# A change to a kernel

A Trainium2 kernel in Tile for eight cores. Each change is traced through the code before it is run; then its result is given, and at the end why.

## The inputs

From the reference program:

~~~python
D_MODEL = 2048
BATCH = 1
SEQ = 256
DEPTH = 1
GRID_W = 64
CTX_LEN = 256
D_MIX = D_MODEL
HEAD_DIM = 128
D_ATTN = D_MIX // 2
N_Q_HEADS = D_ATTN // HEAD_DIM
N_KV_HEADS = 2
Q_PER_KV = N_Q_HEADS // N_KV_HEADS
D_KV = N_KV_HEADS * HEAD_DIM
WINDOW = 128
BLOCK = 128
D_GMLP = D_MIX // 4
N_GMLP_HEADS = D_GMLP // HEAD_DIM
GMLP_CHUNK = 128
D_CONV = D_MIX - D_ATTN - D_GMLP
CONV_WIDTH = 31
Q_END = D_ATTN
K_END = Q_END + D_KV
V_END = K_END + D_KV
G_END = V_END + 2 * D_GMLP
D_IN = G_END + 2 * D_CONV
N_EXPERTS = 16
N_EXPERT_GROUPS = 4
EXPERTS_PER_GROUP = N_EXPERTS // N_EXPERT_GROUPS
TOP_K = 2
D_EXPERT = 1024
ROPE_THETA = 10000.0
EPS = 1e-6
NEG_INF = -1e30
kernel_name = 'hybrid_parallel_heads_dit_block'
_drawn_inputs = setup_float32
def setup_float32(seed: int = 0) -> dict:
    key = jax.random.key(0)
    ks = jax.random.split(key, 26)
    f32 = jnp.float32
    D = D_MODEL
    def nrm(k, shape, s):
        return jax.random.normal(k, shape, f32) * s
    return {
        'x': nrm(ks[0], (BATCH, SEQ, D), 1.0),
        'c': nrm(ks[1], (BATCH, D), 1.0),
        'ctx': nrm(ks[2], (BATCH, CTX_LEN, D), 1.0),
        'c_ctx': nrm(ks[3], (D,), 1.0),
        'w_mod': nrm(ks[4], (DEPTH, D, 6 * D), 0.5 * D ** -0.5),
        'b_mod': nrm(ks[5], (DEPTH, 6 * D), 0.02),
        'norm_mix_g': 1.0 + nrm(ks[6], (DEPTH, D), 0.02),
        'norm_ffn_g': 1.0 + nrm(ks[7], (DEPTH, D), 0.02),
        'w_in': nrm(ks[8], (DEPTH, D, D_IN), D ** -0.5),
        'w_out': nrm(ks[9], (DEPTH, D_MIX, D), D_MIX ** -0.5),
        'q_norm_g': 1.0 + nrm(ks[10], (DEPTH, HEAD_DIM), 0.02),
        'k_norm_g': 1.0 + nrm(ks[11], (DEPTH, HEAD_DIM), 0.02),
        'attn_sink': nrm(ks[12], (DEPTH, N_Q_HEADS), 0.5),
        'gmlp_ln_g': 1.0 + nrm(ks[13], (DEPTH, D_GMLP), 0.02),
        'gmlp_ln_b': nrm(ks[14], (DEPTH, D_GMLP), 0.02),
        'gmlp_w_s': nrm(ks[15], (DEPTH, N_GMLP_HEADS, GMLP_CHUNK, GMLP_CHUNK), GMLP_CHUNK ** -0.5),
        'gmlp_b_s': 1.0 + nrm(ks[16], (DEPTH, N_GMLP_HEADS, GMLP_CHUNK), 0.02),
        'conv_w': nrm(ks[17], (DEPTH, CONV_WIDTH, D_CONV), CONV_WIDTH ** -0.5),
        'conv_b': nrm(ks[18], (DEPTH, D_CONV), 0.02),
        'conv_ln_g': 1.0 + nrm(ks[19], (DEPTH, D_CONV), 0.02),
        'conv_ln_b': nrm(ks[20], (DEPTH, D_CONV), 0.02),
        'w_router': nrm(ks[21], (D, N_EXPERTS), D ** -0.5),
        'router_bias': nrm(ks[22], (N_EXPERTS,), 0.01),
        'w_gate': nrm(ks[23], (DEPTH, N_EXPERTS, D, D_EXPERT), D ** -0.5),
        'w_up': nrm(ks[24], (DEPTH, N_EXPERTS, D, D_EXPERT), D ** -0.5),
        'w_down': nrm(ks[25], (DEPTH, N_EXPERTS, D_EXPERT, D), D_EXPERT ** -0.5),
    }
def setup_float32(seed=0):
    import zlib
    import numpy as np
    out = dict(_drawn_inputs(seed))
    spreads = {}
    factors = {'norm_mix_g': 5.218,
     'q_norm_g': 24.207,
     'k_norm_g': 25.789,
     'attn_sink': 8.0,
     'gmlp_ln_g': 33.024,
     'gmlp_ln_b': 34.322,
     'gmlp_b_s': 32.171,
     'conv_b': 64.0,
     'conv_ln_g': 200.0,
     'conv_ln_b': 64.0,
     'norm_ffn_g': 8.0,
     'router_bias': 7.804}
    for name, (base, spread) in spreads.items():
        noise = np.random.default_rng([zlib.crc32(name.encode()), seed]).standard_normal(out[name].shape)
        drawn = base * np.exp(spread * noise) if base else spread * noise
        out[name] = __import__('jax').numpy.asarray(drawn.astype(out[name].dtype))
    for name, factor in factors.items():
        out[name] = (out[name] * factor).astype(out[name].dtype)
    return out
def setup_inputs():
    return {k: jnp.asarray(v).astype(jnp.bfloat16) for k, v in setup_float32(0).items()}
~~~

## The kernel

This version passes the check below. Parts that the changes do not touch are left out, as marked.

~~~python
from contextlib import ExitStack
import numpy as np
import ml_dtypes
from concourse import mybir
import concourse.bass as bass
BF = mybir.dt.bfloat16
F32 = mybir.dt.float32
ACT = mybir.ActivationFunctionType
ALU = mybir.AluOpType
AX = mybir.AxisListType
C8 = ("core_a", "core_b", "hbm")
GROUPS = [list(range(8))]
KB = 1024
EPS = 1e-6
def input_shard_spec():
    return {
        "w_in": (None, C8, None),
        "w_out": (None, None, C8),
        "w_gate": (None, C8, None, None),
        "w_up": (None, C8, None, None),
        "w_down": (None, C8, None, None),
        "gmlp_w_s": (None, ("core_a", "core_b"), None, None),
# ... lines 23 to 34 left out
def _tables():
# ... lines 36 to 49 left out
    iota = np.tile(i[None, :], (128, 1))
    id64 = np.concatenate([np.eye(64), np.eye(64)], 0)
    b = np.concatenate([np.eye(128), m0, m1, tri, iota, id64], 1).astype(ml_dtypes.bfloat16)
    sel = np.zeros((4, 256), np.float32)
    sel[0, :128] = sel[2, :128] = 1
# ... lines 55 to 62 left out
def kernel(tc, ins, outs):
    nc = tc.nc
    V, S, T, G, SP = nc.vector, nc.scalar, nc.tensor, nc.gpsimd, nc.sync
# ... lines 66 to 74 left out
    with tc.sbuf_pool(name="big", bufs=1) as big, tc.sbuf_pool(name="sm", bufs=1) as sm, \
            tc.psum_pool(name="ps", bufs=1) as pp:
        def at(shape, dt, name, off_kb):
            return big.tile(shape, dt, name=name, offset=int(off_kb * KB), tag=name)
        def st(shape, dt, name, tag=None):
            return sm.tile(shape, dt, name=name, tag=tag or name)
        def P(i, name, dt=F32):
            return pp.tile([128, 512 if dt == F32 else 1024], dt, name=name, tag=f"b{i}")
        def ag(out_t, in_ap, rep, name):
            with tc.collective(replica_groups=GROUPS, shared_outs=[out_t[:]], sems=1) as cc:
                (r,) = cc.sems
                inc = cc.remote_dma_broadcast_einops(out_t[:], in_ap, remote_sem=r, **rep)
                cc.wait_inc(r, inc, acquire=[out_t[:]])
        def dep(a, b):
            tc.add_manual_dep(a.ins, b.ins.name, mybir.DependencyInfo(
                mybir.DependencyClass.Sync, mybir.DependencyReason.DATA))
        AGK = dict(repeat="R p f -> S p R f")
        rowA = at([128, 2, 1280], BF, "rowA", 0)
        rowB = at([128, 2, 2304], BF, "rowB", 5)
        wiv = ins["w_in"][0, :, :].rearrange("(p j) c -> p j c", j=2)
        order = []
        def spq(**kw):
            d = SP.dma_start(**kw)
            if order:
                tc.add_manual_dep(d.ins, order[-1].ins.name, mybir.DependencyInfo(
                    mybir.DependencyClass.NoSync, mybir.DependencyReason.DATA))
            order.append(d)
            return d
        wmv = ins["w_mod"][0, :, :].rearrange("(r p j) (m c) -> p r j m c", r=8, j=2, m=6)
        def load_wm(m, off):
            t = at([128, 8, 2, 256], BF, f"wm{m}", off)
            for j in range(2):
                spq(out=t[:, :, j, :], in_=wmv[:, :, j, m, bass.ds(pid * 256, 256)])
            return t
        wm = {}
        wm[1] = load_wm(1, 14)
        wm[0] = load_wm(0, 22)
        vec = st([24, 256], BF, "vec")
        apid = S.partition_id()
        S.dma_start(out=vec[8:16, :], in_=ins["c"][0, :].rearrange("(r c) -> r c", r=8))
        S.dma_start(out=vec[16:24, :], in_=ins["c_ctx"][:].rearrange("(r c) -> r c", r=8))
        S.dma_start(out=vec[0:6, :], in_=ins["b_mod"][0, :].rearrange("(m c) -> m c", m=6)[:, bass.ds(apid * 256, 256)])
        S.dma_start(out=vec[6:7, :], in_=ins["norm_mix_g"][:, :])
        S.dma_start(out=vec[7:8, :], in_=ins["norm_ffn_g"][:, :])
        cb = st([128, 704], BF, "cb")
        S.dma_start(out=cb[:], in_=cb_d[:, :])
        cf = st([128, 768], F32, "cf")
        identb, mk0, mk1, tri, iota = (cb[:, 128 * i:128 * i + 128] for i in range(5))
        id64 = cb[:, 640:704]
        identf, swapf = cf[:, 0:128], cf[:, 128:256]
        cosT, sinT = cf[:, 256:512], cf[:, 512:768]
        SP.dma_start(out=rowA[:], in_=wiv[:, :, 0:1280])
        xt = at([128, 4, 2048], BF, "xt", 64)
        for tb in range(2):
            SP.dma_start(out=xt[:, tb, :], in_=ins["x"][0, 128 * tb:128 * tb + 128, :])
        cvec = st([37, 128], BF, "cvec")
        for d in range(2):
            sl = slice(64 * d, 64 * d + 64)
            SP.dma_start(out=cvec[0:31, sl], in_=ins["conv_w"][0, :, :])
            SP.dma_start(out=cvec[31:32, sl], in_=ins["conv_b"][:, :])
            SP.dma_start(out=cvec[32:33, sl], in_=ins["conv_ln_g"][:, :])
            SP.dma_start(out=cvec[33:34, sl], in_=ins["conv_ln_b"][:, :])
        SP.dma_start(out=cvec[34:35, :], in_=ins["q_norm_g"][:, :])
        SP.dma_start(out=cvec[35:36, :], in_=ins["k_norm_g"][:, :])
        SP.dma_start(out=cvec[36:37, :], in_=ins["k_norm_g"][:, :])
        gmr = st([128, 4, 128], BF, "gmr")
        rowB_dma = spq(out=rowB[:], in_=wiv[:, :, 1280:3584])
        ctx_dma = [spq(out=xt[:, 2 + tb, :], in_=ins["ctx"][0, 128 * tb:128 * tb + 128, :]) for tb in range(2)]
        spq(out=gmr[:, 2, :], in_=ins["gmlp_w_s"][0, 0, :, :])
        spq(out=cf[:], in_=cf_d[:, :])
        spq(out=gmr[:, 0, 0:64], in_=ins["gmlp_ln_g"][:, :].to_broadcast([128, 64]))
        spq(out=gmr[:, 0, 64:128], in_=ins["gmlp_ln_b"][:, :].to_broadcast([128, 64]))
        spq(out=gmr[:, 1, :], in_=ins["gmlp_b_s"][0, :, :].to_broadcast([128, 128]))
        spq(out=gmr[:, 3, 0:1], in_=ins["attn_sink"][:, :].to_broadcast([128, 1]))
        spq(out=gmr[:, 3, 16:32], in_=ins["router_bias"][:].unsqueeze(0).to_broadcast([128, 16]))
        stA = at([128, 8, 2, 256], BF, "stA", 32)
        stB = at([128, 8, 2, 384], BF, "stB", 40)
        def cpy(eng, stg, dst0, w, src0, per_dest):
            rv = rowA[:] if src0 < 1280 else rowB[:]
            src0 -= 0 if src0 < 1280 else 1280
            cp = eng.copy if eng is S else eng.tensor_copy
            for j in range(2):
                if per_dest:
                    cp(stg[:, :, j, dst0:dst0 + w], rv[:, j, src0:src0 + 8 * w].rearrange("p (s c) -> p s c", c=w))
                else:
                    for g in range(2):
                        cp(stg[:, 4 * g:4 * g + 4, j, dst0:dst0 + w],
                           rv[:, j, src0 + 128 * g:src0 + 128 * g + 128].unsqueeze(1).to_broadcast([128, 4, 128]))
        WA = at([128, 16, 256], BF, "WA", 128)
        WB = at([128, 16, 384], BF, "WB", 136)
        def a2a(dst, src):
            with tc.collective(replica_groups=GROUPS, shared_outs=[dst], sems=1) as cc:
                (r_,) = cc.sems
                inc = cc.remote_dma_broadcast_einops(dst, src, remote_sem=r_, rearrange="R p S c -> S p R c")
                cc.wait_inc(r_, inc, acquire=[dst])
        es = ExitStack()
        es.enter_context(tc.manual_schedule(engines={
            mybir.EngineType.PE, mybir.EngineType.DVE, mybir.EngineType.Activation, mybir.EngineType.Pool}))
        ones = st([128, 128], F32, "ones")
        V.memset(ones[:], 1.0)
        nhalf = st([128, 8], F32, "nhalf")
        G.memset(nhalf[:], -0.5)
        def rsq(a):
            G.tensor_tensor(a, a, nhalf[:, 0:a.shape[1]], ALU.pow)
        onesb = st([128, 128], BF, "onesb")
        V.memset(onesb[:], 1.0)
        pv = P(0, "pv", BF)
        for j in range(2):
            T.transpose(pv[:, 32 * j:32 * j + 24], vec[:, j::2], identb[0:24, 0:24])
        vT = st([128, 2, 24], F32, "vT")
        V.tensor_copy(vT[:], pv[:, 0:64].rearrange("p (j e) -> p j e", j=2)[:, :, 0:24])
        th = st([128, 2, 16], F32, "th")
        act(th[:], vT[:, :, 8:24], ACT.Tanh, scale=0.5)
        sc = st([128, 2, 16], F32, "sc")
        stt(sc[:], th[:], 1.0, vT[:, :, 8:24], ALU.add, ALU.mult)
        cm = st([128, 8, 2, 4], BF, "cm")
        for w in range(2):
            src = sc[:, :, 8 * w:8 * w + 8].rearrange("p j r -> p r j")
            ts(cm[:, :, :, w], src, 0.5, None, ALU.mult)
            stt(cm[:, :, :, 2 + w], src, 0.5, cm[:, :, :, w], ALU.mult, ALU.subtract)
        modf = st([128, 6, 2, 2], F32, "modf")
        def mod_mm(ms, bank):
            pm = P(bank, "pm")
            for m in ms:
                for j in range(2):
                    o = (m * 2 + j) * 4
                    for kt in (*range(0, 16, 2), *range(1, 16, 2)):
                        mm(pm[:, o:o + 4], lhsT=wm[m][:, kt // 2, kt % 2, j::2], rhs=cm[:, kt // 2, kt % 2, :],
                           start=(kt == 0), stop=(kt == 15))
            return pm
        def mod_ev(pm, ms):
            m0, m1 = min(ms), max(ms) + 1
            v = pm[:, 0:48].rearrange("p (m j f) -> p m j f", m=6, j=2)
            lo = st([128, 6, 2, 2], F32, "modlo")
            V.tensor_copy(lo[:, m0:m1], v[:, m0:m1, :, 2:4])
            tt(modf[:, m0:m1], v[:, m0:m1, :, 0:2], lo[:, m0:m1], ALU.add)
            bm = vT[:, :, m0:m1].rearrange("p j m -> p m j").unsqueeze(3).to_broadcast([128, m1 - m0, 2, 2])
            tt(modf[:, m0:m1], modf[:, m0:m1], bm, ALU.add)
        def warm(bank, n, lhs):
            pw = P(bank, "pw")
            for _ in range(n):
                mm(pw[0:lhs.shape[1], :], lhsT=lhs, rhs=cb[:, 128:640], start=True, stop=True)
        pm01 = mod_mm([0, 1], 5)
        mod_ev(pm01, [0, 1])
        e1s = st([128, 2, 4], F32, "e1s")
        gmix = vT[:, :, 6:7].to_broadcast([128, 2, 2])
        stt(e1s[:, :, 0::2], modf[:, 1], 1.0, gmix, ALU.add, ALU.mult)
        e1r = st([128, 8, 8], F32, "e1r")
        V.tensor_copy(e1s[:, :, 1::2], modf[:, 0])
        ag(e1r, e1s[:].rearrange("p a b -> p (a b)"), AGK, "e1")
        ev = e1r[:].rearrange("p r (j f) -> p (r j) f", j=2)
        cpy(V, stA, 0, 128, 0, True)
        cpy(V, stA, 128, 128, 1024, False)
        st_done = V.memset(ones[0:1, 0:1], 1.0)
        dep(rowB_dma, st_done)
        for d_ in ctx_dma:
            tc.add_manual_dep(d_.ins, rowB_dma.ins.name, mybir.DependencyInfo(
                mybir.DependencyClass.NoSync, mybir.DependencyReason.DATA))
        a2a(WA[:].rearrange("p (r j) c -> p r (j c)", j=2), stA[:].rearrange("p s j c -> p s (j c)"))
        xT = at([128, 16, 512], BF, "xT", 80)
        def xq(w, q, bank):
            px = P(bank, "px", BF)
            pv4 = px[:].rearrange("p (k b t) -> p k b t", k=4, b=2)
            for k in range(4):
                kt = 4 * q + k
                for b in range(2):
                    T.transpose(pv4[:, k, b, :], xt[:, 2 * w + b, 256 * (kt // 2) + kt % 2:256 * (kt // 2) + 256:2], identb)
            return px
        def xc(w, q, px):
            dst = xT[:, 4 * q:4 * q + 4, 256 * w:256 * w + 256]
            src = px[:].rearrange("p (k t) -> p k t", k=4)
            if q % 2:
                V.tensor_copy(dst, src)
            else:
                S.copy(dst, src)
        shm = st([128, 16, 4], BF, "shm")
        for q in range(4):
            xc(0, q, xq(0, q, 2 + q % 2))
        V.tensor_copy(shm[:, :, 0:2], ev[:, :, 1::2])
        tt(shm[:, :, 2:4], ev[:, :, 1::2], shm[:, :, 0:2], ALU.subtract)
        pcv = P(6, "pcv", BF)
        T.transpose(pcv[:, 0:37], cvec[:], identb[0:37, 0:37])
        nhi = at([128, 16, 512], BF, "nhi", 96)
        nlo = at([128, 16, 512], BF, "nlo", 112)
        def nhi_(w, kt):
            c = slice(256 * w, 256 * w + 256)
            act(nhi[:, kt, c], xT[:, kt, c], ACT.Copy, scale=ev[:, kt, 2 * w:2 * w + 1])
        onpool = ((4, 6, 8, 10, 12, 14), (3, 6, 9, 12, 15))
        def nlo_(w, kt):
            c = slice(256 * w, 256 * w + 256)
            a = ev[:, kt, 2 * w:2 * w + 1]
            if kt in onpool[w]:
                tp = at([128, 256], F32, f"ntmp{w}{kt}", (168, 10)[w] + onpool[w].index(kt) % 2)
                G.tensor_scalar(tp[:], xT[:, kt, c], a, None, ALU.mult)
                G.tensor_tensor(nlo[:, kt, c], tp[:], nhi[:, kt, c], ALU.subtract)
            else:
                return stt(nlo[:, kt, c], xT[:, kt, c], a, nhi[:, kt, c], ALU.mult, ALU.subtract)
        for kt in range(16):
            nhi_(0, kt)
        for kt in (0, 1, 2, 3, 4, 6, 5, 8, 7, 10):
            nlo_(0, kt)
        cpy(V, stB, 0, 64, 1536, True)
        cpy(V, stB, 64, 64, 2560, True)
        cpy(V, stB, 128, 128, 1280, False)
        cpy(V, stB, 256, 64, 2048, True)
        cpy(V, stB, 320, 64, 3072, True)
        a2a(WB[:].rearrange("p (r j) c -> p r (j c)", j=2), stB[:].rearrange("p s j c -> p s (j c)"))
        for kt in (12, 14, 9, 11, 13, 15):
            go = nlo_(0, kt)
        n0 = len(order)
        for m, o in ((3, 14), (4, 22), (2, 0), (5, 32)):
            wm[m] = load_wm(m, o)
        dep(order[n0], go)
        wo = at([128, 16, 256], BF, "wo", 148)
        wov = ins["w_out"][0, :, :]
        wr = st([128, 2, 16], BF, "wr")
        selt = st([4, 256], F32, "selt")
        ownm = st([128, 2, 16], F32, "ownm")
        iwt = st([128, 20], F32, "iwt")
        xown = st([128, 2, 256], BF, "xown")
        spq(out=selt[:], in_=sel_d[:, :])
        spq(out=wo[:, 0:8, :], in_=wov[0:1024, :].rearrange("(c p) f -> p c f", p=128))
        spq(out=wr[:], in_=ins["w_router"][:, :].rearrange("(p j) e -> p j e", j=2))
        spq(out=wo[0:64, 8:16, :], in_=wov[1024:1536, :].rearrange("(c p) f -> p c f", p=64))
        spq(out=ownm[:].rearrange("p a b -> p (a b)"), in_=own_d[bass.ds(pid, 1), :].to_broadcast([128, 32]))
        spq(out=iwt[:], in_=iw_d[:, :].to_broadcast([128, 20]))
        spq(out=wo[64:128, 8:16, :], in_=wov[1536:2048, :].rearrange("(c p) f -> p c f", p=64))
        spq(out=xown[:], in_=ins["x"][0, :, :].rearrange("(b p) c -> p b c", p=128)[:, :, bass.ds(pid * 256, 256)])
        gv_ = ins["w_gate"][0, :, :, :].rearrange("e (r p j) c -> e p r j c", r=8, j=2)
        uv_ = ins["w_up"][0, :, :, :].rearrange("e (r p j) c -> e p r j c", r=8, j=2)
        dv_ = ins["w_down"][0, :, :, :].rearrange("e (h p) c -> e p h c", p=128)
        chain, gate = [], []
        def pre(d, first):
            if len(chain) >= 2:
                dep(d, chain[-2])
            else:
                gate[:] = first or gate
                for x_ in gate:
                    dep(d, x_)
            chain.append(d)
        def load_gu(v, e, off, nm, first=(), qs=slice(0, 4)):
            tl = []
            for q in range(4)[qs]:
                t = at([128, 2, 2, 1024], BF, f"{nm}{e}{q}", off + 8 * q)
                pre(SP.dma_start(out=t[:], in_=v[e, :, 2 * q:2 * q + 2]), first)
                tl.append(t)
            return tl
        def load_dn(e, off, first=()):
            tl = []
            for q in range(4):
                t = at([128, 2, 2048], BF, f"dn{e}{q}", off + 8 * q)
                pre(SP.dma_start(out=t[:], in_=dv_[e, :, 2 * q:2 * q + 2, :]), first)
                tl.append(t)
            return tl
        zq, zk, mB = P(0, "zq"), P(1, "zk"), P(7, "mB")
        shc = st([128, 5, 2], F32, "shc")
        shs = st([128, 5, 4], F32, "shs")
        BL = ((WA, 0), (WA, 128), (WB, 0), (WB, 256), (WB, 128))
        def shifts(bs):
            for b in bs:
                w_, c0 = BL[b]
                for kt in range(16):
                    mm(mB[:, 4 * b:4 * b + 4], lhsT=w_[:, kt, c0:c0 + 128], rhs=shm[:, kt, :], start=(kt == 0), stop=(kt == 15))
            b0, b1 = bs[0], bs[-1] + 1
            V.tensor_copy(shs[:, b0:b1].rearrange("p a b -> p (a b)"), mB[:, 4 * b0:4 * b1])
            tt(shc[:, b0:b1], shs[:, b0:b1, 0:2], shs[:, b0:b1, 2:4], ALU.add)
        for kt in range(16):
            for i, n in enumerate((nhi, nlo)):
                fl = dict(start=(kt == 0 and i == 0), stop=(kt == 15 and i == 1))
                mm(zq[:, 0:256], lhsT=WA[:, kt, 0:128], rhs=n[:, kt, 0:256], **fl)
                mm(zk[:, 0:256], lhsT=WA[:, kt, 128:256], rhs=n[:, kt, 0:256], **fl)
        ss = st([128, 4], F32, "ss")
        rst = st([128, 4], F32, "rst")
        dgs = [None, None]
        prb = P(4, "prb")
        rb = st([128, 512], F32, "rb")
        def tnorm1(w, tbs):
            junk = at([128, 2048], BF, f"junk{tbs[0]}", (164, 44)[w])
            for tb in tbs:
                act(junk[:], xt[:, tb, :], ACT.Square, accum_out=ss[:, tb:tb + 1])
        def trst(w):
            c = slice(2 * w, 2 * w + 2)
            ts(rst[:, c], ss[:, c], 1.0 / 2048, EPS, ALU.mult, ALU.add)
            rsq(rst[:, c])
        def tnorm2(w):
            dgs[w] = at([128, 2, 128], F32, f"dg{w}", (170, 167)[w])
            for tb in (2 * w, 2 * w + 1):
                ts(dgs[w][:, tb - 2 * w, :], identf, rst[:, tb:tb + 1], None, ALU.mult)
        def tnorm3(w):
            c = slice(2 * w, 2 * w + 2)
            o = slice(256 * w, 256 * w + 256)
            mm(prb[:, o], lhsT=ones[:], rhs=dgs[w][:].rearrange("p a b -> p (a b)"), start=True, stop=True)
            S.copy(rb[:, o], prb[:, o])
        cvT = st([128, 37], F32, "cvT")
        gq = st([128, 1], F32, "gq")
        V.tensor_copy(cvT[:], pcv[:, 0:37])
        ts(gq[:], cvT[:, 34:35], float(128 ** -0.5), None, ALU.mult)
        shifts((0, 1))
        tnorm1(0, (0, 1))
        trst(0)
        diag = at([128, 16, 128], BF, "diag", 156)
        ypad = st([128, 288], BF, "ypad")
        G.memset(ypad[:], 0.0)
        tnorm2(0)
        yq = at([128, 256], F32, "yq", 164)
        yk = at([128, 512], F32, "yk", 165)
        sq = st([128, 256], F32, "sq")
        sk = st([128, 512], F32, "sk", tag="f2k")
        rqk = st([128, 6], F32, "rqk")
        dgk = at([128, 4, 128], F32, "dgk", 12)
        def kstat(cols, nm):
            n = len(cols)
            for i, (src, tb) in enumerate(cols):
                mm(mB[:, 400 + nm + i:401 + nm + i], lhsT=src[:, 128 * tb:128 * tb + 128], rhs=ones[:, 0:1], start=True, stop=True)
            ts(rqk[:, nm:nm + n], mB[:, 400 + nm:400 + nm + n], 1.0 / 128, EPS, ALU.mult, ALU.add)
            rsq(rqk[:, nm:nm + n])
        zg, zc, zgv = P(2, "zg"), P(3, "zc"), P(5, "zgv")
        h = slice(64, 128)
        def zcol(dst, c0, kts=range(16)):
            for kt in kts:
                for i, n in enumerate((nhi, nlo)):
                    mm(dst[:, 0:256], lhsT=WB[:, kt, c0:c0 + 128], rhs=n[:, kt, 0:256],
                       start=(kt == 0 and i == 0), stop=(kt == 15 and i == 1))
        def half(kts):
            for kt in kts:
                nhi_(1, kt)
        def half2(kts):
            for kt in kts:
                nlo_(1, kt)
        xc(1, 0, xq(1, 0, 5))
        zcol(zc, 256, range(0, 4))
        tnorm3(0)
        xc(1, 1, xq(1, 1, 6))
        half(range(0, 4))
        zcol(zc, 256, range(4, 8))
        tt(yq[:], zq[:, 0:256], rb[:, 0:256], ALU.mult)
        tt(yk[:, 0:256], zk[:, 0:256], rb[:, 0:256], ALU.mult)
        xc(1, 2, xq(1, 2, 2))
        half2(range(0, 4))
        half(range(4, 8))
        zcol(zc, 256, range(8, 12))
        xc(1, 3, xq(1, 3, 5))
        half2(range(4, 8))
        half(range(8, 12))
        zcol(zc, 256, range(12, 16))
        shifts((2, 3, 4))
        uca = st([128, 256], F32, "uca")
        cg = st([128, 256], F32, "cg")
        tt(cg[h], zc[h, 0:256], rb[h, 0:256], ALU.mult)
        ts(cg[h], cg[h], shc[h, 3, 0:1], None, ALU.add)
        tnorm1(1, (2,))
        act(cg[h], cg[h], ACT.Tanh, scale=0.5)
        for kt in range(12, 16):
            nhi_(1, kt)
        for kt in range(8, 16):
            nlo_(1, kt)
        G.memset(diag[:], 0.0)
        G.tensor_tensor(diag[:, :, 64:128], id64.unsqueeze(1).to_broadcast([128, 16, 64]),
                        cvT[:, 0:31:2].unsqueeze(2).to_broadcast([128, 16, 64]), ALU.mult)
        G.tensor_tensor(diag[:, 0:15, 0:64], id64.unsqueeze(1).to_broadcast([128, 15, 64]),
                        cvT[:, 1:31:2].unsqueeze(2).to_broadcast([128, 15, 64]), ALU.mult)
        act(sq[:], yq[:], ACT.Square, bias=shc[:, 0, 0:1])
        act(sk[:, 0:256], yk[:, 0:256], ACT.Square, bias=shc[:, 1, 0:1])
        tnorm1(1, (3,))
        for kt in range(16):
            for i, n in enumerate((nhi, nlo)):
                mm(zk[:, 256:512], lhsT=WA[:, kt, 128:256], rhs=n[:, kt, 256:512],
                   start=(kt == 0 and i == 0), stop=(kt == 15 and i == 1))
        ts(yq[:], yq[:], shc[:, 0, 0:1], gq[:], ALU.add, ALU.mult)
        ts(yk[:, 0:256], yk[:, 0:256], shc[:, 1, 0:1], cvT[:, 35:36], ALU.add, ALU.mult)
        psw = P(0, "psw")
        mm(psw[:, 0:256], lhsT=swapf, rhs=yq[:], start=True, stop=True)
        mm(psw[:, 256:512], lhsT=swapf, rhs=yk[:, 0:256], start=True, stop=True)
        zcol(zg, 0, range(8))
        dgv = st([128, 3, 128], F32, "dgv", tag="gmf")
        ts(dgv[0:64, 2, 0:64], identf[0:64, 0:64], shc[0:64, 3, 0:1], None, ALU.mult)
        trst(1)
        tmp = at([128, 512], F32, "tmp", 8)
        tt(tmp[:, 0:256], psw[:, 0:256], sinT, ALU.mult)
        tt(yq[:], yq[:], cosT, ALU.mult)
        tnorm2(1)
        tnorm3(1)
        zcol(zg, 0, range(8, 16))
        tt(tmp[:, 256:512], psw[:, 256:512], sinT, ALU.mult)
        tt(yk[:, 0:256], yk[:, 0:256], cosT, ALU.mult)
        tt(yk[:, 256:512], zk[:, 256:512], rb[:, 256:512], ALU.mult)
        act(sk[:, 256:512], yk[:, 256:512], ACT.Square, bias=shc[:, 1, 1:2])
        tt(yq[:], yq[:], tmp[:, 0:256], ALU.add)
        tt(yk[:, 0:256], yk[:, 0:256], tmp[:, 256:512], ALU.add)
        for w in range(2):
            ts(dgv[:, w, :], identf, shc[:, 4, w:w + 1], None, ALU.mult)
        tt(uca[:], zg[:, 0:256], rb[:, 0:256], ALU.mult)
        ts(uca[:], uca[:], shc[:, 2, 0:1], None, ALU.add)
        stt(uca[h], cg[h], 1.0, uca[h], ALU.add, ALU.mult)
        hi64 = st([128, 256], BF, "hi64")
        ts(hi64[h], uca[h], 0.5, None, ALU.mult)
        stt(ypad[h, 15:271], uca[h], 0.5, hi64[h], ALU.mult, ALU.subtract)
        V.tensor_copy(ypad[0:64, 15:271], hi64[h])
        pm34 = mod_mm([3, 4], 6)
        kstat([(sq, 0), (sq, 1), (sk, 0), (sk, 1), (sk, 2), (sk, 3)], 0)
        ts(yk[:, 256:512], yk[:, 256:512], shc[:, 1, 1:2], cvT[:, 35:36], ALU.add, ALU.mult)
        pcn = P(3, "pcn")
        for k in range(16):
            mm(pcn[:, 0:257], lhsT=diag[:, k, :], rhs=ypad[:, 2 * k:2 * k + 257], start=(k == 0), stop=(k == 15))
        mod_ev(pm34, [3, 4])
        e1bs = st([128, 2, 2], F32, "e1bs")
        stt(e1bs[:, :, 0:1], modf[:, 4, :, 0:1], 1.0, vT[:, :, 7:8], ALU.add, ALU.mult)
        V.tensor_copy(e1bs[:, :, 1:2], modf[:, 3, :, 0:1])
        e2s = st([128, 12], F32, "e2s")
        V.tensor_copy(e2s[:, 8:12], e1bs[:].rearrange("p a b -> p (a b)"))
        for tb in range(4):
            ts(dgk[:, tb, :], identf, rqk[:, 2 + tb:3 + tb], None, ALU.mult)
        mm(mB[:, 320:384], lhsT=ones[0:64, :], rhs=dgv[0:64, 2, 0:64], start=True, stop=True)
        mm(mB[:, 64:320], lhsT=ones[:], rhs=dgv[:, 0:2].rearrange("p a b -> p (a b)"), start=True, stop=True)
        for tb in range(2):
            for kt in range(16):
                for i, n in enumerate((nhi, nlo)):
                    mm(zgv[:, 64 * tb:64 * tb + 64], lhsT=n[:, kt, 128 * tb:128 * tb + 128], rhs=WB[:, kt, 256:320],
                       start=(kt == 0 and i == 0), stop=(kt == 15 and i == 1))
        yc = st([128, 2, 256], F32, "yc")
        V.tensor_copy(yc[h, 1, :], pcn[0:64, 1:257])
        stt(yc[h, 0, :], pcn[h, 0:256], cvT[h, 31:32], yc[h, 1, :], ALU.add, ALU.add)
        act(yc[h, 1, :], yc[h, 0, :], ACT.Square)
        svb = st([128, 384], F32, "svb")
        V.tensor_copy(svb[:, 0:320], mB[:, 64:384])
        pkr = P(2, "pkr")
        mm(pkr[:], lhsT=ones[:], rhs=dgk[:].rearrange("p a b -> p (a b)"), start=True, stop=True)
        sinkc = st([128, 1], F32, "sinkc")
        G.tensor_copy(sinkc[:], gmr[:, 3, 0:1])
        rbias = st([128, 16], F32, "rbias")
        G.tensor_copy(rbias[:], gmr[:, 3, 16:32])
        vg = st([128, 2, 64], F32, "vg")
        for tb in range(2):
            stt(vg[:, tb, :], zgv[:, 64 * tb:64 * tb + 64], rst[:, tb:tb + 1], svb[:, 256:320], ALU.mult, ALU.add)
        act(vg[:], vg[:], ACT.Gelu_apprx_tanh)
        act(uca[0:64, :], uca[0:64, :], ACT.Gelu_apprx_tanh)
        for tb in range(2):
            for w in range(2):
                i = 408 + 2 * tb + w
                mm(mB[:, i:i + 1], lhsT=yc[h, w, 128 * tb:128 * tb + 128], rhs=ones[h, 0:1], start=True, stop=True)
        V.tensor_copy(e2s[:, 4:8], mB[:, 408:412])
        vsq = st([128, 2, 64], F32, "vsq", tag="cg")
        tt(vsq[:], vg[:], vg[:], ALU.mult)
        e2v = e2s[:, 0:4].rearrange("p (t w) -> p t w", w=2)
        V.tensor_reduce(e2v[:, :, 0], vg[:], AX.X, ALU.add)
        V.tensor_reduce(e2v[:, :, 1], vsq[:], AX.X, ALU.add)
        e2r = st([128, 8, 12], F32, "e2r")
        ag(e2r, e2s[:], AGK, "e2")
        wrf = st([128, 2, 16], F32, "wrf")
        G.tensor_copy(wrf[:], wr[:])
        wr2 = st([128, 2, 16], F32, "wr2")
        e4s = st([128, 50], F32, "e4s")
        shreps = []
        shrp = st([128, 2, 128], F32, "shrp", tag="sq")
        for j in range(2):
            G.tensor_scalar(wr2[:, j, :], wrf[:, j, :], e1bs[:, j, 0:1], None, ALU.mult)
            shrep = shrp[:, j, :]
            G.tensor_scalar(shrep, ones[:], e1bs[:, j, 1:2], None, ALU.mult)
            shreps.append(shrep)
        gs = e2r[:, :, 8:12].rearrange("p r (j f) -> p r j f", j=2)
        tt(yk[:], yk[:], pkr[:], ALU.mult)
        mix = st([128, 3, 256], BF, "mix")
        pSs, mxs, pes = [], [], []
        for qb in range(2):
            pS = P(qb, "pS")
            lq = yq[:, 128 * qb:128 * qb + 128]
            mblk = 1 - qb
            mm(pS[:, 128 * mblk:128 * mblk + 128], lhsT=identb, rhs=(mk0, mk1)[qb], start=True, stop=False)
            mm(pS[:, 128 * mblk:128 * mblk + 128], lhsT=lq, rhs=yk[:, 128 * mblk:128 * mblk + 128], start=False, stop=True)
            mm(pS[:, 128 * qb:128 * qb + 128], lhsT=lq, rhs=yk[:, 128 * qb:128 * qb + 128], start=True, stop=True)
            mm(pS[:, 256:512], lhsT=lq, rhs=yk[:, 256:512], start=True, stop=True)
            pSs.append(pS)
        zv = P(6, "zv")
        vt = at([128, 4, 128], BF, "vt", 171)
        for tb in range(4):
            for kt in range(16):
                mm(zv[:, 128 * tb:128 * tb + 128], lhsT=nhi[:, kt, 128 * tb:128 * tb + 128], rhs=WB[:, kt, 128:256],
                   start=(kt == 0), stop=(kt == 15))
        pm25 = mod_mm([2, 5], 5)
        gmf = st([128, 3, 128], F32, "gmf")
        G.tensor_copy(gmf[:, 0:2, :], gmr[:, 0:2, :])
        def smax(qb):
            pS = pSs[qb]
            mx = st([128, 4], F32, f"mx{qb}")
            V.reduce_max(mx[:, 0:1], pS[:], axis=AX.X)
            rqc = rqk[:, qb:qb + 1]
            ts(mx[:, 0:1], mx[:, 0:1], rqc, sinkc[:], ALU.mult, ALU.max)
            ts(mx[:, 0:1], mx[:, 0:1], -1.0, None, ALU.mult)
            pe = at([128, 512], F32, f"pe{qb}", (167, 8)[qb])
            act(pe[:], pS[:], ACT.Exp, bias=mx[:, 0:1], scale=rqc, accum_out=mx[:, 1:2])
            act(mx[:, 2:3], sinkc[:], ACT.Exp, bias=mx[:, 0:1])
            mxs.append(mx)
            pes.append(pe)
        def snorm(qb):
            mx = mxs[qb]
            tt(mx[:, 3:4], mx[:, 1:2], mx[:, 2:3], ALU.add)
            V.reciprocal(mx[:, 3:4], mx[:, 3:4])
            pb = at([128, 512], BF, f"pb{qb}", (169, 10)[qb])
            ts(pb[:], pes[qb][:], mx[:, 3:4], None, ALU.mult)
            return pb
        smax(0)
        smax(1)
        s2 = st([128, 2, 2, 2], F32, "s2")
        e2_done = V.tensor_reduce(s2[:].rearrange("p a b c -> p (a b c)"), e2r[:, :, 0:8].rearrange("p r f -> p f r"), AX.X, ALU.add)
        mu = st([128, 2, 2], F32, "mu")
        var = st([128, 2, 2], F32, "var")
        ts(mu[:], s2[:, :, :, 0], 1.0 / 512, None, ALU.mult)
        tt(var[:], mu[:], mu[:], ALU.mult)
        stt(var[:], s2[:, :, :, 1], 1.0 / 512, var[:], ALU.mult, ALU.subtract)
        ts(var[:], var[:], 0.0, EPS, ALU.max, ALU.add)
        rsq(var[:].rearrange("p a b -> p (a b)"))
        chain[:] = []
        g0 = load_gu(gv_, 0, 64, "g", [e2_done], slice(0, 3))
        pb0 = snorm(0)
        pb1 = snorm(1)
        mr = st([128, 2], F32, "mr")
        tt(mr[:], mu[:, 1, :], var[:, 1, :], ALU.mult)
        dg2 = st([128, 4, 128], F32, "dg2", tag="sq2")
        for tb in range(2):
            ts(dg2[:, tb, :], identf, var[:, 1, tb:tb + 1], None, ALU.mult)
            ts(dg2[:, 2 + tb, :], identf, mr[:, tb:tb + 1], None, ALU.mult)
        pr2 = P(3, "pr2")
        mm(pr2[:], lhsT=ones[:], rhs=dg2[:].rearrange("p a b -> p (a b)"), start=True, stop=True)
        for tb in range(4):
            stt(vt[:, tb, :], zv[:, 128 * tb:128 * tb + 128], rst[:, tb:tb + 1],
                svb[:, 0:128] if tb < 2 else svb[:, 128:256], ALU.mult, ALU.add)
        mod_ev(pm25, [2])
        mod_ev(pm25, [5])
        dg3 = st([128, 4, 128], F32, "dg3", tag="f2k")
        for i, m in enumerate((2, 5)):
            for j in range(2):
                G.tensor_scalar(dg3[:, 2 * i + j, :], identf, modf[:, m, j, 0:1], None, ALU.mult)
        po = P(4, "po")
        def pv_(qb, pb):
            pt = P((2, 6)[qb], "pt", BF)
            for b in range(4):
                T.transpose(pt[:, 128 * b:128 * b + 128], pb[:, 128 * b:128 * b + 128], identb)
            pts = at([128, 512], BF, f"pts{qb}", (170, 11)[qb])
            S.copy(pts[:], pt[:, 0:512])
            return pts
        def pvm(qb, pts):
            for b in range(4):
                mm(po[:, 128 * qb:128 * qb + 128], lhsT=vt[:, b, :], rhs=pts[:, 128 * b:128 * b + 128],
                   start=(b == 0), stop=(b == 3))
# ... lines 619 to 625 left out
        for tb in range(2):
            ts(vg[:, tb, :], vg[:, tb, :], mu[:, 0, tb:tb + 1], var[:, 0, tb:tb + 1], ALU.subtract, ALU.mult)
        tt(vg[:], vg[:], gmf[:, 0, 0:64].unsqueeze(1).to_broadcast([128, 2, 64]), ALU.mult)
        tt(vg[:], vg[:], gmf[:, 0, 64:128].unsqueeze(1).to_broadcast([128, 2, 64]), ALU.add)
        pvm(1, pts1)
        pmx = P(5, "pmx")
# ... lines 632 to 640 left out
        tt(yc[h, 0, :], yc[h, 0, :], pr2[h, 256:512], ALU.subtract)
        ts(yc[h, 0, :], yc[h, 0, :], cvT[h, 32:33], cvT[h, 33:34], ALU.mult, ALU.add)
        act(yc[h, 1, :], yc[h, 0, :], ACT.Tanh, scale=0.5)
        l = slice(0, 64)
        gmt = st([128, 2, 128], F32, "gmt", tag="cg")
        tt(gmt[l], pmx[l, 0:256].rearrange("p (b t) -> p b t", b=2), gmf[l, 1, :].unsqueeze(1).to_broadcast([64, 2, 128]), ALU.add)
        g2d = gmt[l].rearrange("p b t -> p (b t)")
        tt(g2d, g2d, uca[l, :], ALU.mult)
# ... lines 649 to 696 left out
        L = st([128, 50], F32, "L")
# ... lines 698 to 717 left out
        slf = sl[:].rearrange("p t g i -> p t (g i)")
        tt(slf, scr[:], rbias[:].unsqueeze(1).to_broadcast([128, 2, 16]), ALU.add)
        cmp = st([128, 2, 4, 4, 4], F32, "cmp")
        ceq = st([128, 2, 4, 4, 4], F32, "ceq")
# ... lines 722 to 727 left out
        for tb in range(2):
            other = sl[:, tb].unsqueeze(2).to_broadcast([128, 4, 4, 4])
            mine = sl[:, tb].unsqueeze(3).to_broadcast([128, 4, 4, 4])
            tt(cmp[:, tb], other, mine, ALU.is_gt)
            tt(ceq[:, tb], other, mine, ALU.is_equal)
        w44 = iwt[:, 0:16].rearrange("p (a b) -> p a b", a=4)
        for tb in range(2):
            tt(ceq[:, tb], ceq[:, tb], w44.unsqueeze(1).to_broadcast([128, 4, 4, 4]), ALU.mult)
        tt(cmp[:], cmp[:], ceq[:], ALU.add)
        V.tensor_reduce(cnt[:], cmp[:], AX.X, ALU.add)
# ... lines 738 to 740 left out
        gcm, gce = cmp[:, :, 0], ceq[:, :, 0]
        go = gsc[:].unsqueeze(2).to_broadcast([128, 2, 4, 4])
        gi = gsc[:].unsqueeze(3).to_broadcast([128, 2, 4, 4])
        tt(gcm, go, gi, ALU.is_gt)
        tt(gce, go, gi, ALU.is_equal)
        tt(gce, gce, w44.unsqueeze(1).to_broadcast([128, 2, 4, 4]), ALU.mult)
        tt(gcm, gcm, gce, ALU.add)
        V.tensor_reduce(gm[:], gcm, AX.X, ALU.add)
        ts(gm[:], gm[:], 0.5, None, ALU.is_lt)
        selb = st([128, 2, 16], BF, "selb")
        gmb = gm[:].unsqueeze(3).to_broadcast([128, 2, 4, 4])
        tt(selb[:].rearrange("p t (g i) -> p t g i", g=4), ohg, gmb, ALU.mult)
        tt(ohg, ohg, gmb, ALU.mult)
# ... lines 754 to 759 left out
        V.reciprocal(m1[:, 6:8], m1[:, 6:8])
        tt(scr[:], scr[:], m1[:, 6:8].unsqueeze(2).to_broadcast([128, 2, 16]), ALU.mult)
        rk1 = st([128, 2, 16], F32, "rk1")
        stt(rk1[:].rearrange("p a b -> p (a b)"), prk[:, 0:32], 1.0, oh1[:].rearrange("p a b -> p (a b)"), ALU.add, ALU.mult)
        ro = st([128, 2, 2, 2], F32, "ro")
        big4 = st([128, 2, 2, 16], F32, "big4")
        ob = ownm[:].unsqueeze(1).to_broadcast([128, 2, 2, 16])
        for w, src in enumerate((rk1, scr)):
            tt(big4[:], src[:].unsqueeze(2).to_broadcast([128, 2, 2, 16]), ob, ALU.mult)
            V.tensor_reduce(ro[:, w], big4[:], AX.X, ALU.add)
        ts(ro[:, 0], ro[:, 0], -1.0, None, ALU.add)
# ... lines 771 to 781 left out
        for kt in range(16):
# ... lines 783 to 812 left out
        def gateup(e, w, kts=range(16)):
            for kt in kts:
                t = gu[e][w][kt // 4]
                for hf in range(2):
                    mm(pgu[e][2 * w + hf][:], lhsT=Xg[:, kt, 128 * e:128 * e + 128],
                       rhs=t[:, (kt // 2) % 2, kt % 2, 512 * hf:512 * hf + 512], start=(kt == 0), stop=(kt == 15))
        def silu(e):
            sil = at([128, 1024], F32, f"sil{e}", 140)
            for hf in range(2):
                c = slice(512 * hf, 512 * hf + 512)
                act(sil[:, c], pgu[e][hf][:], ACT.Tanh, scale=0.5)
                stt(sil[:, c], sil[:, c], 1.0, pgu[e][hf][:], ALU.add, ALU.mult)
                stt(hids[e][:, c], sil[:, c], 0.5, pgu[e][2 + hf][:], ALU.mult, ALU.mult)
        def htrans(e):
            pT = P(4 * e, "pT", BF)
            for k in range(8):
                T.transpose(pT[:, 128 * k:128 * k + 128], hids[e][:, 128 * k:128 * k + 128], identb)
            S.copy(hidT[e][:, 0:512], pT[:, 0:512])
            V.tensor_copy(hidT[e][:, 512:1024], pT[:, 512:1024])
# ... lines 832 to 841 left out
        def yev(e, b, p):
            if b % 2:
                S.copy(y[e][:, 512 * b:512 * b + 512], p[:])
            else:
                V.tensor_copy(y[e][:, 512 * b:512 * b + 512], p[:])
        py = [P(b, "py") for b in range(4)]
# ... lines 848 to 855 left out
        py = [P(4 + b, "py") for b in range(4)]
        def down1(k, b):
            mm(py[b][:], lhsT=hidT[1][:, 128 * k:128 * k + 128], rhs=dn[1][k // 2][:, k % 2, 512 * b:512 * b + 512],
               start=(k == 0), stop=(k == 7))
# ... lines 860 to 864 left out
        def scat(tb, b, e, pz):
            mm(pz[:], lhsT=Gt[:, e, 128 * tb:128 * tb + 128], rhs=y[e][:, 512 * b:512 * b + 512], start=(e == 0), stop=(e == 1))
        def zev(tb, par, pz, b=None):
            b = par if b is None else b
            dst = ysend[tb][:, 2 * b:2 * b + 2, :]
            src = pz[:].rearrange("p (s c) -> p s c", s=2)
            if par % 2:
                S.copy(dst, src)
            else:
                V.tensor_copy(dst, src)
        for b in range(4):
            scat(0, b, 0, pz0[b])
        def fin1(b):
            scat(0, b, 1, pz0[b])
            p_ = P(4 + b, "pz")
            scat(1, b, 0, p_)
            scat(1, b, 1, p_)
            zev(0, b, pz0[b])
            zev(1, b + 1, p_, b)
# ... lines 884 to 977 left out
~~~

## The check

Each version is built for the chip and then run in the instruction-level simulator with its race detector on. The run must end, and the outputs must be finite and agree with the reference within bounds. A version can fail by a data race, a semaphore race, a deadlock, NaN or inf, wrong values, a read of memory that it has not written, or a refusal by the build. The simulator fills memory that was never written with NaN and refuses most reads of bytes that still belong to an earlier tile. Tile gives a tile its slot at its first write; tiles of one tag take their slots in the order in which the code first writes them, while other ready work may be reordered; a deadlock over slots is found when the kernel is built.

## Change 1, to the kernel above

~~~diff
--- before.py
+++ after.py
@@ -259,7 +259,7 @@
         def nhi_(w, kt):
             c = slice(256 * w, 256 * w + 256)
             act(nhi[:, kt, c], xT[:, kt, c], ACT.Copy, scale=ev[:, kt, 2 * w:2 * w + 1])
-        onpool = ((4, 6, 8, 10, 12, 14), (3, 6, 9, 12, 15))
+        onpool = ((6, 10, 13), (12, 15))
         def nlo_(w, kt):
             c = slice(256 * w, 256 * w + 256)
             a = ev[:, kt, 2 * w:2 * w + 1]
@@ -271,7 +271,7 @@
                 return stt(nlo[:, kt, c], xT[:, kt, c], a, nhi[:, kt, c], ALU.mult, ALU.subtract)
         for kt in range(16):
             nhi_(0, kt)
-        for kt in (0, 1, 2, 3, 4, 6, 5, 8, 7, 10):
+        for kt in (0, 1, 2, 3, 6, 4, 5, 10):
             nlo_(0, kt)
         cpy(V, stB, 0, 64, 1536, True)
         cpy(V, stB, 64, 64, 2560, True)
@@ -279,7 +279,7 @@
         cpy(V, stB, 256, 64, 2048, True)
         cpy(V, stB, 320, 64, 3072, True)
         a2a(WB[:].rearrange("p (r j) c -> p r (j c)", j=2), stB[:].rearrange("p s j c -> p s (j c)"))
-        for kt in (12, 14, 9, 11, 13, 15):
+        for kt in (13, 7, 8, 9, 11, 12, 14, 15):
             go = nlo_(0, kt)
         n0 = len(order)
         for m, o in ((3, 14), (4, 22), (2, 0), (5, 32)):
@@ -369,13 +369,23 @@
         gq = st([128, 1], F32, "gq")
         V.tensor_copy(cvT[:], pcv[:, 0:37])
         ts(gq[:], cvT[:, 34:35], float(128 ** -0.5), None, ALU.mult)
-        shifts((0, 1))
         tnorm1(0, (0, 1))
         trst(0)
         diag = at([128, 16, 128], BF, "diag", 156)
         ypad = st([128, 288], BF, "ypad")
         G.memset(ypad[:], 0.0)
+        G.memset(diag[:], 0.0)
+        px1 = [xq(1, q, (5, 6, 2, 3)[q]) for q in range(4)]
+        xc(1, 0, px1[0])
+        xc(1, 1, px1[1])
         tnorm2(0)
+        tnorm3(0)
+        xc(1, 2, px1[2])
+        xc(1, 3, px1[3])
+        G.tensor_tensor(diag[:, :, 64:128], id64.unsqueeze(1).to_broadcast([128, 16, 64]),
+                        cvT[:, 0:31:2].unsqueeze(2).to_broadcast([128, 16, 64]), ALU.mult)
+        G.tensor_tensor(diag[:, 0:15, 0:64], id64.unsqueeze(1).to_broadcast([128, 15, 64]),
+                        cvT[:, 1:31:2].unsqueeze(2).to_broadcast([128, 15, 64]), ALU.mult)
         yq = at([128, 256], F32, "yq", 164)
         yk = at([128, 512], F32, "yk", 165)
         sq = st([128, 256], F32, "sq")
@@ -401,22 +411,12 @@
         def half2(kts):
             for kt in kts:
                 nlo_(1, kt)
-        xc(1, 0, xq(1, 0, 5))
-        zcol(zc, 256, range(0, 4))
-        tnorm3(0)
-        xc(1, 1, xq(1, 1, 6))
-        half(range(0, 4))
-        zcol(zc, 256, range(4, 8))
+        zcol(zc, 256)
         tt(yq[:], zq[:, 0:256], rb[:, 0:256], ALU.mult)
         tt(yk[:, 0:256], zk[:, 0:256], rb[:, 0:256], ALU.mult)
-        xc(1, 2, xq(1, 2, 2))
-        half2(range(0, 4))
-        half(range(4, 8))
-        zcol(zc, 256, range(8, 12))
-        xc(1, 3, xq(1, 3, 5))
-        half2(range(4, 8))
-        half(range(8, 12))
-        zcol(zc, 256, range(12, 16))
+        half(range(0, 16))
+        half2((0, 1, 2, 12, 3, 15, 4, 5, 6, 7))
+        shifts((0, 1))
         shifts((2, 3, 4))
         uca = st([128, 256], F32, "uca")
         cg = st([128, 256], F32, "cg")
@@ -424,15 +424,8 @@
         ts(cg[h], cg[h], shc[h, 3, 0:1], None, ALU.add)
         tnorm1(1, (2,))
         act(cg[h], cg[h], ACT.Tanh, scale=0.5)
-        for kt in range(12, 16):
-            nhi_(1, kt)
-        for kt in range(8, 16):
+        for kt in (8, 9, 10, 11, 13, 14):
             nlo_(1, kt)
-        G.memset(diag[:], 0.0)
-        G.tensor_tensor(diag[:, :, 64:128], id64.unsqueeze(1).to_broadcast([128, 16, 64]),
-                        cvT[:, 0:31:2].unsqueeze(2).to_broadcast([128, 16, 64]), ALU.mult)
-        G.tensor_tensor(diag[:, 0:15, 0:64], id64.unsqueeze(1).to_broadcast([128, 15, 64]),
-                        cvT[:, 1:31:2].unsqueeze(2).to_broadcast([128, 15, 64]), ALU.mult)
         act(sq[:], yq[:], ACT.Square, bias=shc[:, 0, 0:1])
         act(sk[:, 0:256], yk[:, 0:256], ACT.Square, bias=shc[:, 1, 0:1])
         tnorm1(1, (3,))
~~~

### Trace

1. The diff, hunk by hunk.
 - `onpool` becomes `((6, 10, 13), (12, 15))`. It picks which `nlo` slices go through Pool, and the parity of `ntmp` offsets 168/169 and 10/11.
 - The window-0 `nlo_` lists are reordered around the `stB` copies and the second `a2a`; `go` is the last call's return value.
 - `shifts((0, 1))` leaves its early place. `G.memset(diag[:], 0.0)` and the two `diag` products move up. All four `xq(1, ...)` go to banks 5, 6, 2, 3, followed by the `xc` copies, with `tnorm3(0)` among them.
 - The interleaved `zcol`/`half`/`half2` code becomes one `zcol(zc, 256)`, `half(range(0, 16))` and a `half2` list. `shifts((0, 1))` now precedes `shifts((2, 3, 4))` (bank 7).
 - The late `nhi_`, `nlo_` and `diag` lines shrink to the six remaining `nlo_` calls.

2. Coverage of `nlo`, window 0. The first list is 0,1,2,3,6,4,5,10 and the second is 13,7,8,9,11,12,14,15. Together they hold 16 distinct values, 0 to 15. Window 1 has 0,1,2,12,3,15,4,5,6,7 and then 8,9,10,11,13,14, again 16 distinct values. `half(range(0, 16))` writes every `nhi` slice of window 1 ahead of both lists. The reader `mm(zk[:, 256:512], ... n[:, kt, 256:512])` stays after all of them, so no slice is read unwritten.

3. Does `go` become None? `nlo_` returns a value only in its else branch. The last call is `nlo_(0, 15)`, and 15 is not in (6, 10, 13), so the `stt` instruction is returned. `dep(order[n0], go)` gets a real object. That `stt` waits on nothing that the `wm3` load produces, since `wm[3]` is first used in `pm34`, so the edge forms no cycle.

4. `ntmp` slots. Window 0: 6 → 168, 10 → 169, 13 → 168 again. Each tile is 256 × 4 = 1 KiB. Tile 13 needs tile 6 released, which happens after the Pool subtract of 6; Pool runs 6, 10, 13 in that order. Nearby are `junk0` at 164–168 and `dg0` at 170–171, both disjoint from 168–170. Window 1: 12 → 10 and 15 → 11, inside old `rowB` (5–14). The last `rowB` reads are the `stB` copies, earlier on Vector. `wm2` takes 0–8, `tmp` 8–10 and `dgk` 12–14, so none overlaps 10–12.

5. `diag` earlier. It holds 16 × 128 × 2 = 4 KiB at 156–160; `wo` ends at 156 and `junk0` starts at 164. The printed lines show no earlier tile there. On Pool the order is `rsq` of `trst(0)`, memset of `ypad`, memset of `diag`, then the products. The products read `cvT`, written by `V.tensor_copy(cvT[:], pcv[:, 0:37])` above them, and `id64`, loaded into `cb`. Slice 15, columns 0:64, keeps the memset's zeros. The Trainium skill's GPSIMD page warns that consecutive Pool instructions do not order its cores; here each partition is written and rewritten by the same core, and Tile generates the dependencies anyway. The operands are all SBUF, so Pool may take them.

6. Can the four `px` tiles deadlock over banks?
 - Bank 5: `pm01` came first, and `mod_ev(pm01, [0, 1])` has read it. `zgv` is written far later.
 - Bank 6: `pcv` came first, and its reader, the `cvT` copy, precedes on Vector.
 - Banks 2 and 3: the window-0 `px` tiles, read by `xc(0, 2)` and `xc(0, 3)` before the `nhi` work. `zg` (2) and `zc` (3) are first written later.

 On the TensorEngine the order is the zq/zk loop, sixteen-plus transposes, `prb`, then `zcol`. `zcol` needs bank 3 freed by `xc(1, 3)` on Vector, whose predecessors are `xc(1, 1)` and `tnorm2(0)`.

7. Follow that chain for a cycle. `tnorm2(0)` needs `rst`, from Pool's `rsq`, which needs `ss` from the two ScalarE squares. ScalarE then runs `xc(1, 0)`, whose transposes read `xt` and `identb`. Its next instruction copies `prb`, whose matmul needs `dg0` and comes after the transposes; those need no ScalarE result still to come. `xc(1, 2)` then frees bank 2. Every edge points backwards, so no engine waits for a later instruction of itself.

8. Does `tnorm2(0)` have `identf`, and do the transposes have the ctx rows? `cf` is loaded behind the ctx loads and `rowB`, and `rowB` waits for `st_done`, which sits before window 0 on Vector. The `wm3` load with its `go` dependency is later in `order`, so `cf` does not sit behind it. No wait runs the wrong way.

9. `yq` and `yk` reuse 164–167 of `junk0`. The squares write `junk0` before `tt(yq[:], ...)`, and the slot passes on release. These `tt` lines read `rb`, copied in `tnorm3(0)`, and `zq`/`zk`, complete since the loop. They do not read `shc`.

10. Who reads `shc` before the moved `shifts((0, 1))`? Its first uses are `shc[h, 3, 0:1]` in `cg` and `shc[:, 0, 0:1]` in the bias of `sq`; both follow the two `shifts` calls. In bank 7, columns 0:8 are filled, copied to `shs`, and columns 8:20 then start. Could `start` of block 2 spoil block 0? The Trainium skill's PSUM page says `first_mm` clears bits, not data, and the groups are closed one after another, so the values survive. The bank tracker keeps the TensorE write off the Vector read.

11. The single `zcol(zc, 256)` issues kt 0 to 15 with start at kt 0, i 0 and stop at kt 15, i 1: the same sum as four pieces. It reads window-0 columns, while `half` and `half2` write columns 256:512, so the regions are disjoint. `zcol` needs WB, whose `stB` copies precede on Vector.

12. ScalarE versus Vector in window 1. `half` on ScalarE needs all `xT` parts, written by `xc(1, 0..3)` beforehand. `half2` then needs `nhi`, and `cg` on Vector comes after `half2`. The ScalarE tanh of `cg` follows `half` and `tnorm1(1, (2,))`, neither of which needs `cg`. `junk2` at 44 overlaps `stB` (40–52), whose sending is ordered by the tile release; its readers stay earlier in code. No cycle appears.

13. Weighing it: every moved reader still follows its writer, every slice is covered once, and bank and offset reuses have their last readers ahead. The riskiest new access is four transposes across banks 5, 6, 2, 3 ahead of `zcol`; `xc(1, 3, px1[3])` ahead of `zcol(zc, 256)` closes it. The forecast is a pass, with some residue for the collective's unseen engine waits.

Verdict before the run: it passes the check (chance of passing: 88 in 100).

### Result

The version passed the check.

## Why change 1 passed

A near version read memory that it had not written, or went out of bounds:

~~~text
concourse.bass_interp.WorkerFailure: Worker process crashed during simulation: 1 (exit code 1), 3 (exit code 1), 4 (exit code 1), 5 (exit code 1), 6 (exit code 1), 7 (exit code 1), 8 (exit code 1)
Worker 1 raised RuntimeError: Attempt to read data for sbuf tensor nhi_313 (id: 33) accessed memory that's uninitialized
(The other workers' errors are in this exception's `raised`, and on stderr.)
~~~

From that version to this one:

~~~diff
--- before.py
+++ after.py
@@ -415,7 +415,6 @@
         tt(yq[:], zq[:, 0:256], rb[:, 0:256], ALU.mult)
         tt(yk[:, 0:256], zk[:, 0:256], rb[:, 0:256], ALU.mult)
-        half(range(0, 8))
+        half(range(0, 16))
         half2((0, 1, 2, 12, 3, 15, 4, 5, 6, 7))
-        half(range(8, 12))
         shifts((0, 1))
         shifts((2, 3, 4))
@@ -426,6 +425,4 @@
         tnorm1(1, (2,))
         act(cg[h], cg[h], ACT.Tanh, scale=0.5)
-        for kt in range(12, 16):
-            nhi_(1, kt)
         for kt in (8, 9, 10, 11, 13, 14):
             nlo_(1, kt)
~~~

The easiest place to break was the `half2` list. It calls `nlo_(1, 12)` and `nlo_(1, 15)` as its fourth and sixth entries, and each of them reads `nhi[:, kt, c]` as an operand of `ALU.subtract`. The `nhi` columns 256:512 of those slices are written only by `nhi_(1, kt)`. `half(range(0, 16))` stands directly above the list, so all sixteen slices are written, in code order, before any `nlo_(1, ...)` reads one.

The near version had `half(range(0, 8))` there, then the same list, then `half(range(8, 12))`, and `nhi_` for 12 to 15 only after the `cg` lines. Slices 12 and 15 were therefore read before their writer appeared. Tile orders a read after writes already in the code, so nothing could hold these reads back. The message names it: "sbuf tensor nhi_313 ... accessed memory that's uninitialized".

The rule comes from the message and the check: most reads of never-written memory are refused, and these reads of `nhi` are among them. Slices 0 to 7 in the list were covered there by `half(range(0, 8))`; 8, 9, 10, 11, 13 and 14 came after their writers in both versions. The message does not name the first instruction that failed; by Pool's code order it is the subtract of `nlo_(1, 12)`, ahead of that of `nlo_(1, 15)`, both on Pool because `onpool[1]` is `(12, 15)`.

On a chip. No chip run of this version is shown, and a pass in the simulator leaves that open.

The trace in hindsight. The forecast was right. Step 2 decided it, by noting that `half(range(0, 16))` writes every slice "ahead of both lists".

Step 6 says "sixteen-plus transposes". The four `xq(1, q, ...)` calls issue 4 × 4 × 2 = 32.

Step 8's "No wait runs the wrong way" covers left-out code only through the printed `order` lines. Step 5 rests partly on "the printed lines show no earlier tile there".

Step 13's "four transposes" is a miscount: they are four groups of eight. It ranks them, over banks 5, 6, 2, 3, as the riskiest access; the near version shows that the `nhi` read by `nlo_(1, 12)` and `nlo_(1, 15)` was the more exposed one.

The pass settles for the simulator the slot, bank and cycle doubts of steps 4, 6, 7 and 12, and step 13's residue about collective waits. `cc.wait_inc` as called here executes nothing and itself holds no engine; this core's later accesses of the buffers in `acquire=` wait for the count.

To carry over. When a call list is reordered so that some slices jump ahead, check for each moved index that the writer of its operand slice already stands above it in the code, not merely that every index is covered once.
